# A change to a kernel

A Trainium2 kernel in Tile. Each change is traced through the code before it is run; then its result is given, and at the end why.

## The inputs

From the reference program:

~~~python
D_MODEL = 1024
BATCH = 1
SEQ = 512
DEPTH = 2
GRID_W = 64
NA_HEADS = 8
NA_HEAD_DIM = 64
NA_WIDTH = NA_HEADS * NA_HEAD_DIM
NA_ROWS = 8
NA_COLS = 16
Q_BLOCK_COLS = 16
KEY_BAND_COLS = Q_BLOCK_COLS + NA_COLS
N_COL_BLOCKS = GRID_W // Q_BLOCK_COLS
F_GROUPS = 4
F_GROUP_DIM = 128
F_WIDTH = F_GROUPS * F_GROUP_DIM
IN_COLS = 3 * NA_WIDTH + F_WIDTH + 2 * D_MODEL
D_FF = 2816
RMS_EPS = 1e-6
kernel_name = "hybrid_na_fnet_macaron_encoder"
_drawn_inputs = setup_inputs
def setup_inputs(seed: int = 0) -> dict:
    key = jax.random.key(seed)
    ks = jax.random.split(key, 20)
    L, D, F = DEPTH, D_MODEL, D_FF
    def w(k, shape, fan_in, mult=1.0):
        return jax.random.normal(k, shape, jnp.float32) * (mult * fan_in ** -0.5)
    def gain(k, shape):
        return 1.0 + 0.05 * jax.random.normal(k, shape, jnp.float32)
    return {
        "x": jax.random.normal(ks[0], (BATCH, SEQ, D), jnp.float32),
        "ffn1_norm": gain(ks[1], (L, D)),
        "ffn1_w_in": w(ks[2], (L, D, 2 * F), D),
        "ffn1_w_out": w(ks[3], (L, F, D), F),
        "mix_norm": gain(ks[4], (L, D)),
        "mix_w_in": w(ks[5], (L, D, IN_COLS), D),
        "mix_gate_bias": 0.1 * jax.random.normal(ks[6], (L, 2, D), jnp.float32),
        "na_rpb": 0.5 * jax.random.normal(ks[7], (L, NA_HEADS, 2 * NA_ROWS - 1, 2 * NA_COLS - 1), jnp.float32),
        "na_w_out": w(ks[8], (L, NA_WIDTH, D), NA_WIDTH),
        "f_w_out": w(ks[9], (L, F_WIDTH, D), F_WIDTH),
        "mix_w_o": w(ks[10], (L, D, D), D),
        "ffn2_norm": gain(ks[11], (L, D)),
        "ffn2_w_in": w(ks[12], (L, D, 2 * F), D),
        "ffn2_w_out": w(ks[13], (L, F, D), F),
        "final_norm": gain(ks[14], (D,)),
    }
def setup_inputs(seed=0):
    import zlib
    import numpy as np
    out = dict(_drawn_inputs(seed))
    spreads = {}
    factors = {'mix_gate_bias': 2.792}
    for name, (base, spread) in spreads.items():
        noise = np.random.default_rng([zlib.crc32(name.encode()), seed]).standard_normal(out[name].shape)
        drawn = base * np.exp(spread * noise) if base else spread * noise
        out[name] = __import__('jax').numpy.asarray(drawn.astype(out[name].dtype))
    for name, factor in factors.items():
        out[name] = (out[name] * factor).astype(out[name].dtype)
    return out
~~~

## The kernel

This version passes the check below. Parts that the changes do not touch are left out, as marked.

~~~python
from contextlib import ExitStack, nullcontext
import numpy as np
import concourse.bass as bass
import concourse.tile as tile
from concourse import mybir
from concourse._compat import with_exitstack
F32 = mybir.dt.float32
F32R = mybir.dt.float32r
BF16 = mybir.dt.bfloat16
I32 = mybir.dt.int32
AF = mybir.ActivationFunctionType
ALU = mybir.AluOpType
AX = mybir.AxisListType
P = 128
D = 1024
T = 512
# ... lines 17 to 22 left out
NH, DH = 8, 64
EPS = 1e-6
NEG = -1.0e30
WARM = 9
AHEAD = 2
# ... lines 28 to 77 left out
):
    nc = tc.nc
    V, S, G, PE = nc.vector, nc.scalar, nc.gpsimd, nc.tensor
    cp = ctx.enter_context(tc.tile_pool(name="cp", bufs=1))
    sp = ctx.enter_context(tc.tile_pool(name="sp", bufs=1))
    np_ = ctx.enter_context(tc.tile_pool(name="np", bufs=1))
    wp = ctx.enter_context(tc.tile_pool(name="wp", bufs=1))
# ... lines 85 to 88 left out
    def nm(s):
        uid[0] += 1
        return f"{s}_{uid[0]}"
    def slot(dt=F32, s="k", shape=(4, 256)):
        return kp.tile([P, *shape], dt, tag="k", name=nm(s), bufs=23)
    def hilo(s):
        t = slot(F32R, s, (2, T))
        return t[:, 0, :], t[:, 1, :]
    def bank(s="ps"):
        return pp.tile([P, T], F32, tag="ps", name=nm(s))
# ... lines 99 to 112 left out
    class Raw:
        def __init__(self, key, n=1024, plus=None):
            self.key, self.n, self.plus, self.t = key, n, plus, None
# ... lines 116 to 123 left out
    class Item:
        def __init__(self, raw, add=None, neg=False, stage=0, parts=1, pieces=1, then=None):
            self.raw, self.add, self.neg, self.stage, self.parts = raw, add, neg, stage, parts
            self.pieces, self.then = pieces, then
# ... lines 128 to 135 left out
        def prep(self, nxt):
            n = self.raw.n
            hi = wp.tile([P, 1024], F32R, tag="whi", name=nm("whi"), bufs=3)[:, 0:n]
            lo = wp.tile([P, 1024], F32R, tag="wlo", name=nm("wlo"), bufs=3)[:, 0:n]
            t = self.raw.t
            self.summed()
            if self.neg:
                S.activation(hi, t, AF.Copy, scale=-1.0)
                self.last = V.scalar_tensor_tensor(lo, t, -1.0, hi.bitcast(F32), ALU.mult, ALU.subtract)
            else:
                for c in range(0, n, n // self.parts):
                    cs = slice(c, c + n // self.parts)
                    S.activation(hi[:, cs], t[:, cs], AF.Copy)
                    if nxt:
                        nxt.summed()
                    self.last = V.tensor_tensor(lo[:, cs], t[:, cs], hi[:, cs].bitcast(F32), ALU.subtract)
            if self.then:
                G.dma_start(out=t, in_=wst[GRAN_AT[self.then]][:, 0:n], accum_op=ALU.add)
            self.out = (hi, lo)
# ... lines 155 to 216 left out
    class Stream:
        def __init__(self):
            self.items = stage_items()
            self.pos = self.loaded = self.prepped = 0
            self.stage = 0
            self.depth = FETCH
# ... lines 223 to 227 left out
        def prep(self, to):
            n = len(self.items)
            while self.prepped < min(to, n) and self.items[self.prepped].stage <= self.stage:
                self.fetch(self.prepped + self.depth)
                ahead = self.items[self.prepped + 1 : min(self.prepped + 2, self.loaded)]
                self.items[self.prepped].prep(ahead[0] if ahead else None)
                self.prepped += 1
# ... lines 235 to 239 left out
        def next(self, ahead=AHEAD):
            self.prep(self.pos + 1 + ahead)
            it = self.items[self.pos]
            self.pos += 1
            return it.out
    ws = Stream()
    raw_pool = [None]
    def mm3(ps, lh, ll, rh, rl, start, stop, again=False):
        PE.matmul(ps, lh, rh, start=start, stop=False, skip_group_check=again)
        PE.matmul(ps, lh, rl, start=False, stop=False, skip_group_check=again)
        PE.matmul(ps, ll, rh, start=False, stop=stop, skip_group_check=again)
    def split(hi, lo, src, scale=None):
        if scale is None:
            S.activation(hi, src, AF.Copy)
            V.tensor_tensor(lo, src, hi.bitcast(F32), ALU.subtract)
            return
        S.activation(hi, src, AF.Copy, scale=scale)
        V.scalar_tensor_tensor(lo, src, scale, hi.bitcast(F32), ALU.mult, ALU.subtract)
    def small(s, n=8):
        return sp.tile([P, 8], F32, tag=s, name=nm(s), bufs=2)[:, 0:n]
# ... lines 260 to 268 left out
    class Norm:
        def __init__(self, idx):
            self.idx = idx
            self.mix = idx % 3 == 1
            self.ssq = small("ssq")
            self.inv = {}
            self.raw = {}
            self.due = []
            self.h = [None, None]
            self.l = [None, None]
# ... lines 279 to 326 left out
        def inverse(self, tb, e, f):
            b = self.ssq[:, 4 + tb : 5 + tb]
            q, mh, r, t = small("sq", 1), small("mh", 1), small("inv", 1), small("rt", 1)
            self.inv[tb] = r
            S.activation(q, b, AF.Sqrt, scale=1.0 / D, bias=e)
            yield
            V.tensor_scalar(mh, b, -0.5 / D, f, ALU.mult, ALU.add)
            V.reciprocal(r, q)
            yield
            V.tensor_scalar(t, r, r, mh, ALU.mult, ALU.mult)
            V.tensor_scalar(r, t, 1.5, r, ALU.add, ALU.mult)
            yield
        def inverses(self, a):
            ms, q, r, t = small("ms", 2), small("sq", 2), small("r", 2), small("rt", 2)
            for b in range(2):
                self.inv[a + b] = r[:, b : b + 1]
            V.tensor_tensor(ms, self.ssq[:, a : a + 2], self.ssq[:, 4 + a : 6 + a], ALU.add)
            yield
            V.tensor_scalar(ms, ms, 1.0 / D, EPS, ALU.mult, ALU.add)
            S.activation(q, ms, AF.Sqrt)
            yield
            V.reciprocal(r, q)
            yield
            V.tensor_tensor(t, r, r, ALU.mult)
            yield
            V.scalar_tensor_tensor(t, t, -0.5, ms, ALU.mult, ALU.mult)
            yield
            V.scalar_tensor_tensor(r, t, 1.5, r, ALU.add, ALU.mult)
            yield
# ... lines 356 to 381 left out
        def spread(self, R):
# ... lines 383 to 385 left out
            src = bass.AP(tensor=row.tensor, offset=row.offset, ap=[[0, P], [1, T]])
            G.dma_start(out=R, in_=src)
    def late_low(parts, again=False):
        for ps, lh, ll, rh, _, start, _ in parts:
            PE.matmul(ps, lh, rh, start=start, stop=False, skip_group_check=again)
            PE.matmul(ps, ll, rh, start=False, stop=False, skip_group_check=again)
        for ps, lh, _, _, rl, _, stop in parts:
            PE.matmul(ps, lh, rl, start=False, stop=stop, skip_group_check=again)
    def product(ps, acts, kts, start, stop=True, again=False, hook=None, by_block=False, ahead=AHEAD):
        h, l, off = acts
        n = (len(kts) + 1) // 2
        def granule(i, w, b):
            res = []
# ... lines 399 to 420 left out
    def product_T(ps, acts, start):
        h, l, off = acts
        c = slice(off, off + 256)
        wh, wl = ws.next()
        for part in range(2):
            for m in range(2):
                to = ps[:, m * 256 : (m + 1) * 256]
                for k in range(4):
# ... lines 429 to 431 left out
                    else:
                        one = start and m == 0 and k == 0
                        PE.matmul(to, wh[:, z], h[:, k, c], start=one, stop=False, skip_group_check=True)
                        PE.matmul(to, wh[:, z], l[:, k, c], start=False, stop=False, skip_group_check=True)
# ... lines 436 to 438 left out
    def parts(src, s):
        h, l = slot(F32R, s + "h"), slot(F32R, s + "l")
        split(h, l, src)
        return h, l, 0
    K4 = list(range(4))
    def snap(ps):
        t = slot(F32, "sn", (2, T))
        for b in range(2):
            S.activation(t[:, b, :], ps[b], AF.Copy)
        return t
    def less(ps, t):
        for b in range(2):
            res = V.tensor_tensor(t[:, b, :], ps[b], t[:, b, :], ALU.subtract)
        return res
    def combos(norm, t4):
# ... lines 454 to 459 left out
        def combine(m):
            p, a, b, op = {
                5: ((0, 0), (0, 0), (0, 1), ALU.subtract),
                7: ((0, 1), (0, 1), (1, 1), ALU.subtract),
                6: ((0, 0), (1, 1), (0, 0), ALU.add),
                4: ((1, 0), (1, 0), (0, 0), ALU.subtract),
# ... lines 466 to 468 left out
            if m != 4 or not t4:
                acts[m] = (slot(F32R, f"t{m}h"), slot(F32R, f"t{m}l"), 0)
            h, l, _ = acts[m]
            S.activation(h, raw[p], AF.Copy)
            yield
            V.tensor_tensor(l, raw[p], h.bitcast(F32), ALU.subtract)
            yield
        return acts, combine
    def stage_ffn(norm, nxt, late):
        hx, lx = norm.h, norm.l
        at = {}
        def at_tile(h, j, c):
            if (h, j, c) not in at:
                at[h, j, c] = slot(F32, "at")
            return at[h, j, c]
        def to_at(a, j, f0, n):
            for q in range(0, n, 2):
                tr = bank("tr").rearrange("p (a b) -> p a b", a=2)
                for k in range(2):
                    for b in range(2):
                        PE.transpose(tr[:, k, b * P : (b + 1) * P], a[:, b, (q + k) * P : (q + k + 1) * P], ident)
                places = [PLACE[f0 + q + k] for k in range(2)]
                h, c, i = places[0]
                if places[1] == (h, c, i + 1):
                    S.activation(at_tile(h, j, c)[:, i : i + 2, :], tr, AF.Copy)
                else:
                    for k, (h, c, i) in enumerate(places):
                        S.activation(at_tile(h, j, c)[:, i, :], tr[:, k, :], AF.Copy)
# ... lines 497 to 500 left out
        def plain(kt, w, kk, js):
            wh, wl = w
            c = slice(kk * T, (kk + 1) * T)
            i, k = divmod(kt, 4)
            parts = []
            for j in js:
                for b in range(2):
                    t = slice((2 * j + b) * P, (2 * j + b + 1) * P)
                    parts.append((pcl[j][b], hx[i][:, k, t], lx[i][:, k, t], wh[:, c], wl[:, c], kt == 0, kt == DT - 1))
# ... lines 510 to 514 left out
        if first:
            for g in range(2):
                w = ws.next()
                for kk in range(2):
                    plain(2 * g + kk, w, kk, (0, 1))
            w2 = [ws.next(), ws.next()]
# ... lines 521 to 524 left out
            with tc.manual_schedule(engines={mybir.EngineType.DVE, mybir.EngineType.Activation}):
                b11, b12, b21, b22 = raw[0, 0], raw[0, 1], raw[1, 0], raw[1, 1]
                V.tensor_tensor(b11, b11, b12, ALU.subtract)
                V.tensor_tensor(b12, b12, b22, ALU.subtract)
# ... lines 529 to 533 left out
                V.tensor_tensor(b21, b21, b22, ALU.subtract)
                acts[6] = parts(b22, "t2")
                ws.prep(ws.pos + 3)
                norm.squares(0, 1)
                norm.squares(1, 1)
                split(*t4, b21)
        late_at = []
        def plain_out():
            for j in range(2):
                th = slot(F32, "th", (2, 256))
                for b in range(2):
                    c = 2 * j + b
                    S.activation(th[:, b, :], pcl[j][b][:, 0:256], AF.Tanh, scale=norm.rh[:, c : c + 1])
# ... lines 547 to 551 left out
                late_at.append((th, j, 0, 2))
        def settle_at():
            while late_at:
                to_at(*late_at.pop(0))
        def gate(g, j):
            th = slot(F32, "th", (2, T))
            for b in range(2):
                c = 2 * j + b
                S.activation(th[:, b, :], g[:, b, :], AF.Tanh, scale=norm.rh[:, c : c + 1])
# ... lines 561 to 568 left out
        def hl(src, c, s):
            n = len(CHUNK[0][c])
            h, l = slot(F32R, s + "h"), slot(F32R, s + "l")
            split(h[:, 0:n, :], l[:, 0:n, :], src)
# ... lines 573 to 576 left out
        def update(ps, i, j, sign, bs=(0, 1)):
# ... lines 578 to 581 left out
        for c in range(3):
            steps.append((1, c, lambda c=c: part(0, 0, c)))
        for c in range(3):
            steps.append((2, c, lambda c=c: part(1, 0, c)))
        for c in range(3):
            steps.append((5, c, lambda c=c: comb(part(0, 0, c), part(0, 0, c), part(0, 1, c), ALU.subtract)))
            steps.append((6, c, lambda c=c: comb(part(0, 0, c), part(0, 0, c), part(1, 1, c), ALU.add)))
            steps.append((7, c, lambda c=c: comb(part(0, 1, c), part(0, 1, c), part(1, 1, c), ALU.subtract)))
            steps.append((3, c, lambda c=c: part(1, 1, c)))
        for c in range(3):
            steps.append((4, c, lambda c=c: comb(part(1, 0, c), part(1, 0, c), part(0, 0, c), ALU.subtract)))
# ... lines 593 to 610 left out
        def half_gate(g, j):
            r = R[:, j * 256 : (j + 1) * 256].unsqueeze(1).to_broadcast([P, 2, 256])
            th = slot(F32, "th", (2, 256))
            V.tensor_tensor(g, g, r, ALU.mult)
            S.activation(th, g, AF.Tanh, scale=0.5)
# ... lines 616 to 620 left out
        def first_block():
            f0 = 2
            def snap_T(ps):
                t = slot(F32, "sn", (2, 256))
                S.activation(t, ps.rearrange("p (m t) -> p m t", m=2), AF.Copy)
                return t
            def less_T(ps, t):
                V.tensor_tensor(t, ps.rearrange("p (m t) -> p m t", m=2), t, ALU.subtract)
# ... lines 629 to 632 left out
            if len(norm.due) == 2:
                norm.quad(*norm.due.pop(0))
# ... lines 635 to 639 left out
            sb = snap(pb)
# ... lines 641 to 660 left out
            less(pa, sb)
# ... lines 662 to 666 left out
            times(z2, [sb[:, 0, :], sb[:, 1, :]], 1)
# ... lines 668 to 675 left out
            late_at.extend([(z2, 1, f0, 4), (z1, 0, f0, 4)])
        if not first:
            R = slot(F32, "R", (2, T))[:, 0, :]
            first_block()
        for jb in range(0 if first else 1, NB):
            f0 = 2 + 4 * jb
            if first and jb == 0:
                with tc.manual_schedule(engines={mybir.EngineType.DVE, mybir.EngineType.Activation}):
# ... lines 684 to 692 left out
                    sb = snap(pb)
                    norm.rstd()
            else:
                pa, pb, s1, sb = two(jb)
# ... lines 697 to 706 left out
            less(pa, sb)
# ... lines 708 to 710 left out
            times(z2, [sb[:, 0, :], sb[:, 1, :]], 1)
# ... lines 712 to 716 left out
            late_at += [(z2, 1, f0, 4), (z1, 0, f0, 4)]
        if late or nxt.mix:
            tc.keep_in_program_order(S.activation(small("sq", 1), ones, AF.Sqrt))
        ps = {}
        for i, (m, c, _) in enumerate(steps):
# ... lines 722 to 727 left out
            if m == 4 and c == 0 and nxt.mix:
                make(i + 2)
                ws.finish_stage()
                swap_pools(1)
            product(
                ps[key], made.pop(i), list(range(len(CHUNK[0][c]))), c == 0 and m in (1, 2, 3, 5, 7), c == 2,
# ... lines 734 to 737 left out
            if m == 4 and c == 0 and not late:
                with tc.manual_schedule(engines={mybir.EngineType.DVE, mybir.EngineType.Activation}):
# ... lines 740 to 750 left out
            if m == 4 and c == 0 and late:
                gf[0] = slot(F32, "gf", (D,))
# ... lines 753 to 774 left out
            elif late:
                with (
                    tc.issue_after(ws.items[-1].last.ins),
                    tc.manual_schedule(engines={mybir.EngineType.DVE, mybir.EngineType.Activation}),
                ):
                    ready = nxt.inverses(2)
                    next(ready)
                    gained(2, 0)
                    next(ready)
# ... lines 784 to 786 left out
                    scaled(nxt, 2)
                    update(ps[7], 1, 0, 1, (0,))
                    nxt.squares(1, 0, (0,))
                    root = [nxt.inverse(b, *nxt.terms(b)) for b in range(2)]
                    next(root[0])
                    gained(3, 0)
                    gained(3, 1)
                    scaled(nxt, 3)
                    update(ps[7], 1, 0, 1, (1,))
                    nxt.squares(1, 0, (1,))
                    next(root[1])
                    next(root[0])
                    gained(0, 0)
                    next(root[0])
                    gained(0, 1)
                    scaled(nxt, 0)
                    next(root[1])
                    next(root[1])
# ... lines 805 to 816 left out
    def gained(tb, i):
        if tb not in ob:
            ob[tb] = slot(F32, "o", (D,))
        o_, v, g, _ = half(tb, i)
        V.tensor_tensor(o_, v, g, ALU.mult)
    def scaled(norm, tb):
        o_, _, _, to = half(tb)
        S.activation(o_, o_, AF.Copy, scale=norm.inv[tb])
        nc.sync.dma_start(out=to, in_=o_)
    def whole(norm, tb, i):
        if tb not in ob:
            ob[tb] = slot(F32, "o", (D,))
        o_, v, g, to = half(tb, i)
        V.scalar_tensor_tensor(o_, v, norm.inv[tb], g, ALU.mult, ALU.mult)
        nc.sync.dma_start(out=to, in_=o_)
    def stage_mixer(l, norm, nxt):
# ... lines 833 to 839 stand in the diff
        xs = [(norm.h[i][:, k, :], norm.l[i][:, k, :]) for i in range(2) for k in range(4)]
        G.dma_start(out=ch, in_=chan)
        dfs, rots = [], []
        def constants():
            for _ in range(2):
                dfs.append(hilo("dft"))
            rt = slot(F32, "rot", (2, T))
            for hl in range(2):
                for c in range(2):
                    tc.keep_in_program_order(G.dma_start(out=dfs[c][hl], in_=dft[hl, c]))
# ... lines 850 to 858 stand in the diff
            def out():
                t = tmp(s="q")
                V.tensor_tensor(t, ps, R, ALU.mult)
                hi, lo = hilo("q")
                if scale is None:
                    S.activation(hi, t, AF.Copy)
                else:
                    S.activation(hi, t, AF.Copy, scale=scale)
                def rest():
                    if scale is None:
                        V.tensor_tensor(lo, t, hi.bitcast(F32), ALU.subtract)
                    else:
                        V.scalar_tensor_tensor(lo, t, scale, hi.bitcast(F32), ALU.mult, ALU.subtract)
                    return hi, lo
                return rest
            return out
# ... lines 875 to 881 stand in the diff
                        next(steps[m])
                step(5)
                def t1():
                    step(5, 2)
                    norm.squares(1, 0)
                pa = pair("A")
                product(pa, acts[1], K4, True, hook=t1)
                root = norm.rstd_steps()
                next(root)
                ws.items[ws.prepped + 1].summed()
                next(root)
                norm.spread(R)
                ws.prep(ws.pos + 3)
                low10 = norm.quad_high(*norm.due.pop(0))
                s1 = snap(pa)
                norm.low01()
                step(6, 2)
                pb = pair("B")
                product(pb, acts[5], K4, True, hook=low10)
                sb = snap(pb)
                S.activation(small("sq", 1), ones, AF.Exp)
                step(6)
                q0 = proj_T(DH**-0.5)
                step(7, 2)
                product(pa, acts[6], K4, False, again=True, hook=lambda: step(7))
                s2 = snap(pa)
                k0 = proj_T(None)
# ... lines 909 to 914 left out
                q1 = proj_T(DH**-0.5)
# ... lines 916 to 921 left out
                uh, ul = slot(F32R, "uh", (2, T)), slot(F32R, "ul", (2, T))
                S.activation(uh, s2, AF.Copy)
                q[1] = q1()
                norm.flip()
                product(pa, acts[7], K4, False, again=True, hook=lambda: V.tensor_tensor(ul, s2, uh.bitcast(F32), ALU.subtract))
                constants()
                S.activation(mir, mirror, AF.Copy)
                flipped = []
                for c in range(2):
                    pm = bank()
                    PE.matmul(pm, mir, uh[:, 1 - c, :], start=True, stop=False)
                    PE.matmul(pm, mir, ul[:, 1 - c, :], start=False, stop=True)
                    t = tmp(s="uf")
                    S.activation(t, pm, AF.Copy, scale=norm.rflip[:, c : c + 1])
                    flipped.append(t)
                less(pa, sb)
                k1 = proj_T(None)
                us, rest = [[], []], []
                for c in range(2):
                    for op in (ALU.add, ALU.subtract):
                        w = tmp(s="ue")
                        V.scalar_tensor_tensor(w, s1[:, c, :], norm.r[:, c : c + 1], flipped[c], ALU.mult, op)
                        hi, lo = hilo("u")
                        S.activation(hi, w, AF.Copy)
                        us[c].append((hi, lo))
                        rest.append((lo, w, hi))
# ... lines 948 to 969 stand in the diff
            for par in range(2):
                cs = slice(par * 256, (par + 1) * 256)
                for c in range(2):
# ... lines 973 to 1004 stand in the diff
        def proj_k(hp):
            k[hp] = proj_T(None)()()
        def bias_for(hp):
            bms[hp] = []
            for e in range(2):
                res = mp.tile([P, 3, 256], F32, tag="bm", name=nm("bm"), bufs=4)
                nc.sync.dma_start(out=res, in_=bias_in[(l * NH + 2 * hp + e)])
                bms[hp].append(res)
        def att_scores(i):
            hp, pr = divmod(i, 2)
            (qh, ql), (kh, kl) = q[hp], k[hp]
            ps = [bank(), bank()]
            for jj in range(2):
                j = 2 * pr + jj
                ks = slice(BAND[j] * 64, BAND[j] * 64 + 256)
                qs = slice(j * P, (j + 1) * P)
                for i, (a, b) in enumerate(((qh, kh), (qh, kl), (ql, kh))):
                    for e in range(2):
                        r = slice(64 * e, 64 * e + 64)
                        PE.matmul(
# ... lines 1025 to 1055 stand in the diff
                for e in range(2):
                    for c in range(2):
                        PE.transpose(
# ... lines 1059 to 1064 stand in the diff
                res.append((hi, lo))
            return res
        def att_out(i, p_):
            hp, pr = divmod(i, 2)
            po = bank()
            hs = slice(hp * P, (hp + 1) * P)
            for jj in range(2):
                ph, pl = p_[jj]
                for c in range(2):
                    vh, vl = vch[BAND[2 * pr + jj] + 2 * c]
                    cs = slice(c * 256, (c + 1) * 256)
                    mm3(po[:, jj * 256 : jj * 256 + 256], vh[:, hs], vl[:, hs], ph[:, cs], pl[:, cs], c == 0, c == 1)
            pv = po.rearrange("p (a e q) -> p a e q", a=2, e=2)
            oh, ol = [z[:, pr * 256 : pr * 256 + 256].rearrange("p (a q) -> p a q", a=2) for z in o[hp]]
# ... lines 1079 to 1085 stand in the diff
                att_out(i, pt_.pop(i))
        def att_next(hp):
            if hp:
                for i in (2 * hp - 2, 2 * hp - 1):
                    pt_[i] = att_trans(sc.pop(i))
            if hp < 4:
                ps = [att_scores(i) for i in (2 * hp, 2 * hp + 1)]
                for i, p in zip((2 * hp, 2 * hp + 1), ps):
                    sc[i] = att_probs(i, p)
        def rows_of(src, tb, w, kts=range(4), ps=None):
            ps = bank() if ps is None else ps
            t = slice(tb * P, (tb + 1) * P)
            for kt in kts:
                h_, l_ = src[kt]
                wh, wl = w[kt // 2]
                c = slice((kt % 2) * T, (kt % 2 + 1) * T)
                mm3(ps, h_[:, t], l_[:, t], wh[:, c], wl[:, c], kt == 0, kt == 3)
            return ps
        fs, ns = {}, {}
        def fill(src, to, i, w=None):
            ahead = w is not None
            w = w or [ws.next(), ws.next()]
            for tb in range(TB):
                if tb % 2 == 0:
                    to[i, tb // 2] = slot(F32, "fs", (2, T))
                    if ahead and tb == 0:
                        two = [rows_of(src, b, w, (0, 1, 2)) for b in range(2)]
                ps = rows_of(src, tb, w, (3,), two[tb]) if ahead and tb < 2 else rows_of(src, tb, w)
                S.activation(to[i, tb // 2][:, tb % 2, :], ps, AF.Copy)
                yield
        def gate_block(i, bias, acts, after):
            r = norm.r
            def arg(src, which, j):
                t = src if src is not None else slot(F32, "ga", (2, T))
                for b in range(2):
                    c = 2 * j + b
                    V.scalar_tensor_tensor(
                        t[:, b, :], pa[b] if src is None else t[:, b, :], r[:, c : c + 1],
                        bias[which][:, i * T : (i + 1) * T], ALU.mult, ALU.add,
                    )
                S.activation(t, t, AF.Tanh, scale=0.5)
# ... lines 1127 to 1130 left out
            def both(j):
                if j in done and (i, j) in ns:
                    V.tensor_tensor(fs[i, j], fs[i, j], ns[i, j], ALU.add)
                done.append(j)
# ... lines 1135 to 1144 left out
            for m in ORDER:
# ... lines 1146 to 1149 left out
                elif m == 5:
                    pb = pair("B")
                    product(pb, acts[5], K4, True)
                    sb = snap(pb)
                elif m == 6:
                    product(pa, acts[6], K4, False, again=True)
                    with tc.manual_schedule(engines={mybir.EngineType.Activation}):
# ... lines 1157 to 1162 left out
                elif m == 7:
                    product(pa, acts[7], K4, False, again=True)
                    less(pa, sb)
                    with_f(arg(sb, 1, 1), 1)
# ... lines 1167 to 1172 left out
                    with_f(arg(None, 1, 0), 0)
                if m in after:
                    after[m]()
            return ga if (i, 0) not in ns else [fs[i, 0], fs[i, 1]]
        def merge(i, ga, w, j):
            for b in range(2):
                ps = rows_of(o, 2 * j + b, w)
                g = ga[j][:, b, :]
                V.scalar_tensor_tensor(g, g, 1.0, ps, ALU.add, ALU.mult)
            V.tensor_tensor(ga[j], ga[j], fs[i, j], ALU.add)
        mq = {}
        def to_channels(i, ga, j):
            mq[i, j] = slot(F32, "mq")
            for q in range(2):
                tr = bank("tr").rearrange("p (a b) -> p a b", a=2)
                for k in range(2):
                    for b in range(2):
# ... lines 1190 to 1196 stand in the diff
        f_fill = f_rows()
# ... lines 1198 to 1226 stand in the diff
        bias_for(3)
        f_some(2)
        att_outs(1)
        f_some(1)
        B = {(i, j): [z[i].bitcast(F32)[:, :, j * 256 : (j + 1) * 256] for z in (hx, lx)] for i in range(2) for j in range(2)}
        def minus(p, q, s):
            t = [slot(F32, s), slot(F32, s)]
            for z in range(2):
                V.tensor_tensor(t[z], p[z], q[z], ALU.subtract)
                yield t
            V.tensor_tensor(t[0], t[0], t[1], ALU.add)
            yield t
        att_next(3)
        f_some(2)
        att_outs(2)
        f_some(1)
        first = minus(B[0, 0], B[0, 1], "t1")
        next(first)
        att_next(4)
        swap_pools(0)
        next(first)
        f_some(1)
        att_outs(3)
        t12, _ = next(first)
        ws.prep(ws.pos + 2)
        bias = []
        for which in range(2):
            b_ = slot(F32, "gb", (D,))
            src = bass.AP(tensor=gbias.tensor, offset=gbias.offset + (2 * l + which) * D, ap=[[0, P], [1, D]])
            nc.sync.dma_start(out=b_, in_=src)
            bias.append(b_)
        acts = {1: (hx[0], lx[0], 0), 2: (hx[1], lx[1], 0), 3: (hx[1], lx[1], 256), 4: (hx[0], lx[0], 256)}
        def high(src, s):
            h = slot(F32R, s + "h")
            S.activation(h, src, AF.Copy)
            return h
        def low(h, src, s):
            l_ = slot(F32R, s + "l")
            V.tensor_tensor(l_, src, h.bitcast(F32), ALU.subtract)
            return h, l_, 0
        with tc.manual_schedule(engines={mybir.EngineType.DVE, mybir.EngineType.Activation}):
            h1 = high(t12, "t1")
            ws.prep(ws.pos + 3)
            third = minus(B[0, 1], B[1, 1], "t3")
            next(third)
# ... lines 1272 to 1275 left out
            next(third)
            acts[6] = low(h2, t12, "t2")
            w = [ws.next(), ws.next()]
        for _ in fill(o, ns, 0, w):
            pass
        def behind_weights():
            return tc.issue_after(ws.items[ws.prepped - 1].last.ins)
        def third_parts():
            with behind_weights():
                t3, _ = next(third)
                h3 = high(t3, "t3")
                acts[7] = low(h3, t3, "t3")
        def fourth():
            with behind_weights():
                V.tensor_tensor(t12, B[1, 0][0], t12, ALU.subtract)
                V.tensor_tensor(t12, t12, B[1, 0][1], ALU.add)
                split(hx[0][:, :, 256:512], lx[0][:, :, 256:512], t12)
        ga0 = gate_block(0, bias, acts, {1: third_parts, 6: fourth})
        ga1 = gate_block(1, bias, acts, {5: lambda: to_channels(0, ga0, 1), 2: lambda: to_channels(0, ga0, 0)})
        m00, m01 = mq[0, 0], mq[0, 1]
        a1 = parts(m00, "m1")
        a5 = combo(m00, m00, m01, ALU.subtract, "m5")
        w = [ws.next(), ws.next()]
        merge(1, ga1, w, 1)
        merge(1, ga1, w, 0)
        pa = pair("wA")
        product(pa, a1, K4, True, hook=lambda: to_channels(1, ga1, 1))
# ... lines 1303 to 1311 left out
        V.tensor_tensor(m01, m01, m11, ALU.subtract)
# ... lines 1313 to 1316 left out
        with tc.manual_schedule(engines={mybir.EngineType.PE}):
            with tc.manual_schedule(engines={mybir.EngineType.DVE}):
                put(pc, 0, 0, 1, (0,))
                product(pa, a6, K4, False, again=True, ahead=1)
# ... lines 1321 to 1323 left out
                a4 = combo(m10, m10, m00, ALU.subtract, "m4")
# ... lines 1325 to 1331 left out
        product(pa, a4, K4, False, again=True, hook=lambda: nxt.quad(0, 1))
# ... lines 1333 to 1335 left out
    def put(ps, i, j, sign, bs=(0, 1)):
# ... lines 1337 to 1341 left out
    def ffn_raw(n):
        return scope_pool[0].tile([P, 1024], F32, tag="raw", name=nm("raw"), bufs=9)[:, 0:n]
    def mix_raw(n):
        return slot(F32, "raw", (1024,))
    scope_pool = [None]
    def swap_pools(kind, fetch=True):
# ... lines 1348 to 1350 left out
        name = nm("stage")
        scope_pool[0] = scope[0].enter_context(tc.tile_pool(name=name, bufs=1, reuse_waits="tile"))
# ... lines 1353 to 1357 left out
        if fetch:
            ws.enter(ws.stage + 1)
    S.dma_start(out=gn, in_=gains)
    swap_pools(0, False)
    norm = Norm(0)
    with tc.manual_schedule(engines={mybir.EngineType.SP}):
        for kts in ((0,), (1,), (2, 3), (4, 5), (6, 7)):
            src = slot(F32, "xt", (2, T))[:, 0 : len(kts), :]
            nc.sync.dma_start(out=src, in_=xtr[:, kts[0] : kts[-1] + 1, :])
            ws.fetch(kts[-1] // 2 + 1)
            for k, kt in enumerate(kts):
                norm.given(*divmod(kt, 4), src[:, k, :])
        ws.fetch(6)
# ... lines 1371 to 1373 left out
        ws.fetch(10)
# ... lines 1375 to 1377 left out
        norm, nxt = nxt, Norm(3 * l + 2)
        stage_mixer(l, norm, nxt)
        norm, nxt = nxt, Norm(3 * l + 3)
        stage_ffn(norm, nxt, l == L - 1)
        norm = nxt
# ... lines 1383 to 1391 left out
def _weights(g):
    wst = np.zeros((len(GRAN), P, 1024), np.float32)
    for l in range(L):
        for w in (1, 2):
# ... lines 1396 to 1406 left out
            for j in range(NB):
                c0 = 256 + T * j
                for i in range(2):
                    k1, k2 = (2 * i, 2 * i + 1), (4 + 2 * i, 5 + 2 * i)
                    for q, m, k in (("a", gate, k1), ("b", gate, k2), ("c", up, k1), ("d", up, k2)):
# ... lines 1412 to 1420 left out
        _, v, u, ga, gf = np.split(wi, [1024, 1536, 2048, 3072], axis=1)
        for i, z in enumerate(_qk_granules(wi)):
            wst[GRAN_AT[s, "qk", i]] = z
        def four(name, i, w1, c1, w2, c2):
            for z in range(2):
                k1, k2 = (2 * z, 2 * z + 1), (4 + 2 * z, 5 + 2 * z)
                for q, m, c, k in (("a", w1, c1, k1), ("b", w1, c1, k2), ("c", w2, c2, k1), ("d", w2, c2, k2)):
# ... lines 1428 to 1441 left out
def _bias(rpb):
    t = np.full((L * NH, P, 3, 256), NEG, np.float32)
# ... lines 1444 to 1446 left out
    for cls, j in ((0, 0), (1, 1), (2, 3)):
# ... lines 1448 to 1452 left out
        t[:, :, cls, :] = np.where(ok, tables[:, dr, dc], np.float32(NEG))
    return t
def _constants():
# ... lines 1456 to 1465 left out
    hi = _round12(full)
    dft = np.stack([hi, full - hi]).reshape(2, 2, P, T)
# ... lines 1468 to 1471 left out
    return dft, chan, np.eye(P, dtype=np.float32), rot
def kernel(**inputs):
# ... lines 1474 to 1486 left out
    bias = _bias(g["na_rpb"])
# ... lines 1488 to 1490 left out
    arrays = dict(xin=xin, xtr=xtr, wst=wst, gains=gains, gfin=gfin, gbias=gbias, bias=bias, dft=dft, chan=chan, ident=ident, rot=rot)
# ... lines 1492 to 1500 left out
~~~

## The check

Each version is built for the chip and then run in the instruction-level simulator with its race detector on. The run must end, and the outputs must be finite and agree with the reference within bounds. A version can fail by a data race, a semaphore race, a deadlock, NaN or inf, wrong values, a read of memory that it has not written, or a refusal by the build. The simulator fills memory that was never written with NaN and refuses most reads of bytes that still belong to an earlier tile. Tile gives a tile its slot at its first write; tiles of one tag take their slots in the order in which the code first writes them, while other ready work may be reordered; a deadlock over slots is found when the kernel is built.

## Change 1, to the kernel above

~~~diff
--- before.py
+++ after.py
@@ -833,7 +833,7 @@
         mp = mix_pool[0]
         mir = mp.tile([P, P], F32R, tag="mir", name=nm("mir"), bufs=1)
         def tmp(dt=F32, s="x"):
-            return mp.tile([P, T], dt, tag="tmp", name=nm(s), bufs=8)
+            return mp.tile([P, T], dt, tag="tmp", name=nm(s), bufs=11)
         ch = mp.tile([P, 2, 2, P], F32R, tag="ch", name=nm("ch"), bufs=1)
         R = mp.tile([P, T], F32, tag="R", name=nm("R"), bufs=1)
         hx, lx = norm.h, norm.l
@@ -850,9 +850,9 @@
                 src = bass.AP(tensor=rot.tensor, offset=rot.offset + hl * T, ap=[[0, P], [1, T]])
                 rots.append(rt[:, hl, :])
                 tc.keep_in_program_order(G.dma_start(out=rots[hl], in_=src))
-        def proj_T(scale):
+        def proj_T(scale, ahead=AHEAD):
             ps = bank()
-            wh, wl = ws.next()
+            wh, wl = ws.next(ahead)
             for kt in range(DT):
                 c = slice(kt * P, (kt + 1) * P)
                 mm3(ps, wh[:, c], wl[:, c], *xs[kt], kt == 0, kt == DT - 1)
@@ -875,7 +875,7 @@
         def proj_UV():
             acts, combine = combos(norm, None)
             ws.depth = 8
-            with tc.manual_schedule(engines={mybir.EngineType.DVE, mybir.EngineType.Activation}):
+            if True:
                 steps = {m: combine(m) for m in (5, 6, 7, 4)}
                 def step(m, n=1):
                     for _ in range(n):
@@ -948,22 +948,9 @@
                         if len(rest) > 1:
                             l_, w_, h_ = rest.pop(0)
                             V.tensor_tensor(l_, w_, h_.bitcast(F32), ALU.subtract)
-                vt = [None] * 4
-                def v_out(c, src):
-                    t = vt[c] = slot(F32R, "v", (2, T))
-                    split(t[:, 0, :], t[:, 1, :], src, norm.r[:, c : c + 1])
                 product(pa, acts[4], K4, False, again=True)
-                l_, w_, h_ = rest.pop(0)
-                V.tensor_tensor(l_, w_, h_.bitcast(F32), ALU.subtract)
-                k1 = k1()
-                v_out(2, sb[:, 0, :])
-                k[1] = k1()
-                v_out(3, sb[:, 1, :])
             ws.depth = FETCH
-            for b in range(2):
-                v_out(b, pa[b])
-            return us, vt
-        bt, yf = [], []
+            return us, rest[0], k1, [pa[0], pa[1], sb[:, 0, :], sb[:, 1, :]]
         def four_pos(g):
             ps = bank()
             gs = slice(g * P, (g + 1) * P)
@@ -973,32 +960,49 @@
                     uh, ul = u[c][par]
                     dh, dl = dfs[c]
                     mm3(ps[:, cs], uh[:, gs], ul[:, gs], dh[:, cs], dl[:, cs], c == 0, c == 1)
+            return ps
+        def rotated(ps, hook=None):
             m1, m2, b_ = tmp(s="m1"), tmp(s="m2"), tmp(s="bt")
             V.tensor_tensor(m1, ps, rots[0], ALU.mult)
             V.tensor_tensor(m2, ps, rots[1], ALU.mult)
+            if hook:
+                hook()
             V.tensor_tensor(b_[:, 0:256], m1[:, 0:256], m2[:, 256:512], ALU.add)
             V.tensor_tensor(b_[:, 256:512], m1[:, 256:512], m2[:, 0:256], ALU.subtract)
-            hi, lo = hilo("b")
-            split(hi, lo, b_)
-            bt.append((hi, lo))
-        def four_ch(g):
-            bh, bl = bt[g]
+            return b_
+        def high_of(t, s):
+            hi, lo = hilo(s)
+            S.activation(hi, t, AF.Copy)
+            def low_of():
+                V.tensor_tensor(lo, t, hi.bitcast(F32), ALU.subtract)
+                return hi, lo
+            return low_of
+        def four_ch(b):
+            bh, bl = b
             p1, p2 = bank(), bank()
             mm3(p1[:, 0:258], ch[:, 0, 0, :], ch[:, 0, 1, :], bh[:, 0:258], bl[:, 0:258], True, True)
             mm3(p2[:, 0:256], ch[:, 1, 0, :], ch[:, 1, 1, :], bh[:, 256:512], bl[:, 256:512], True, True)
+            return p1, p2
+        def four_q(p2):
             qs = tmp(s="fq")
             V.memset(qs[:, 0:1], 0.0)
             S.activation(qs[:, 1:256], p2[:, 1:256], AF.Copy)
+            return qs
+        def four_y(p1, qs):
             y = tmp(s="fy")
             V.tensor_tensor(y[:, 0:256], p1[:, 0:256], qs[:, 0:256], ALU.subtract)
             V.tensor_copy(y[:, 256:257], p1[:, 256:257])
             V.tensor_tensor(y[:, 511:256:-1], p1[:, 1:256], qs[:, 1:256], ALU.add)
+            return y
+        def four_high(y):
             hi, lo = hilo("y")
             yv = y.rearrange("p (r b c) -> p b r c", r=8, b=8)
             hv = hi.rearrange("p (b r c) -> p b r c", b=8, r=8)
             S.activation(hv, yv, AF.Copy)
-            V.tensor_tensor(lo.rearrange("p (b r c) -> p b r c", b=8, r=8), yv, hv.bitcast(F32), ALU.subtract)
-            yf.append((hi, lo))
+            def low_of():
+                V.tensor_tensor(lo.rearrange("p (b r c) -> p b r c", b=8, r=8), yv, hv.bitcast(F32), ALU.subtract)
+                return hi, lo
+            return low_of
         o, q, k, bms = [], {}, {}, {}
         def proj_q(hp):
             q[hp] = proj_T(DH**-0.5)()()
@@ -1025,31 +1029,42 @@
                             ps[e][:, jj * 256 : (jj + 1) * 256], a[r, qs], b[r, ks], start=i == 0, stop=i == 2
                         )
             return ps
-        def att_probs(i, ps):
-            hp, pr = divmod(i, 2)
-            s_ = [tmp(s="s"), tmp(s="s")]
-            nmx = sp.tile([P, 4], F32, tag="nmx", name=nm("nmx"), bufs=4)
-            sm = sp.tile([P, 4], F32, tag="sm", name=nm("sm"), bufs=4)
-            rs = sp.tile([P, 4], F32, tag="rs", name=nm("rs"), bufs=4)
-            for e in range(2):
+        class Probs:
+            def __init__(self, i, ps):
+                self.i, self.ps, self.s = i, ps, [tmp(s="s"), tmp(s="s")]
+                self.nmx, self.sm, self.rs = [
+                    sp.tile([P, 4], F32, tag=t, name=nm(t), bufs=4) for t in ("nmx", "sm", "rs")
+                ]
+            def maxes(self, e):
+                hp, pr = divmod(self.i, 2)
                 for jj in range(2):
                     c, z = slice(jj * 256, (jj + 1) * 256), 2 * e + jj
                     V.tensor_tensor_reduce(
-                        s_[e][:, c], ps[e][:, c], bms[hp][e][:, pr + jj, :], -1.0, -NEG, ALU.add, ALU.min, nmx[:, z : z + 1]
+                        self.s[e][:, c], self.ps[e][:, c], bms[hp][e][:, pr + jj, :], -1.0, -NEG, ALU.add, ALU.min,
+                        self.nmx[:, z : z + 1],
                     )
-            for e in range(2):
+            def exps(self, e):
                 for jj in range(2):
                     c, z = slice(jj * 256, (jj + 1) * 256), 2 * e + jj
-                    S.activation(
-                        s_[e][:, c], s_[e][:, c], AF.Exp, scale=-1.0, bias=nmx[:, z : z + 1], accum_out=sm[:, z : z + 1]
-                    )
-                V.reciprocal(rs[:, 2 * e : 2 * e + 2], sm[:, 2 * e : 2 * e + 2])
-            for e in range(2):
+                    t = self.s[e][:, c]
+                    S.activation(t, t, AF.Exp, scale=-1.0, bias=self.nmx[:, z : z + 1], accum_out=self.sm[:, z : z + 1])
+            def inverse(self, e):
+                V.reciprocal(self.rs[:, 2 * e : 2 * e + 2], self.sm[:, 2 * e : 2 * e + 2])
+            def scaled(self, e):
                 for jj in range(2):
                     c, z = slice(jj * 256, (jj + 1) * 256), 2 * e + jj
-                    S.activation(s_[e][:, c], s_[e][:, c], AF.Copy, scale=rs[:, z : z + 1])
-            return s_
-        def att_trans(s_):
+                    S.activation(self.s[e][:, c], self.s[e][:, c], AF.Copy, scale=self.rs[:, z : z + 1])
+        def att_probs(i, ps):
+            p_ = Probs(i, ps)
+            for e in range(2):
+                p_.maxes(e)
+            for e in range(2):
+                p_.exps(e)
+                p_.inverse(e)
+            for e in range(2):
+                p_.scaled(e)
+            return p_.s
+        def transposed(s_):
             res = []
             for jj in range(2):
                 pt = bank()
@@ -1059,6 +1074,11 @@
                             pt[:, (2 * c + e) * P : (2 * c + e + 1) * P],
                             s_[e][:, jj * 256 + c * P : jj * 256 + (c + 1) * P], ident,
                         )
+                res.append(pt)
+            return res
+        def att_trans(s_):
+            res = []
+            for pt in transposed(s_):
                 hi, lo = hilo("p")
                 with tc.high_priority():
                     split(hi, lo, pt)
@@ -1079,7 +1099,6 @@
             for e in range(2):
                 r = slice(64 * e, 64 * e + 64)
                 split(oh[r], ol[r], pv[r, :, e, :])
-        sc, pt_ = {}, {}
         def att_outs(hp):
             o.append(hilo("o"))
             for i in (2 * hp, 2 * hp + 1):
@@ -1190,7 +1209,7 @@
                         d = (2 * q + k) * P
                         PE.transpose(tr[:, k, b * P : (b + 1) * P], ga[j][:, b, d : d + P], ident)
                 S.activation(mq[i, j][:, 2 * q : 2 * q + 2, :], tr, AF.Copy)
-        u, vt = proj_UV()
+        yf = []
         def f_rows():
             for i in range(2):
                 yield from fill(yf, fs, i)
@@ -1198,29 +1217,119 @@
         def f_some(n):
             for _ in range(n):
                 next(f_fill)
-        for g in range(4):
-            four_pos(g)
-        proj_q(2)
-        bias_for(0)
-        vs = []
-        for s in range(3):
-            t = slot(F32R, "vs", (2, T))
-            nc.sync.dma_start(out=t[0:64].bitcast(F32), in_=vt[s][64:128].bitcast(F32))
-            nc.sync.dma_start(out=t[64:128].bitcast(F32), in_=vt[s + 1][0:64].bitcast(F32))
-            vs.append(t)
-        vch = {i: (t[:, 0, :], t[:, 1, :]) for i, t in ((0, vt[0]), (1, vs[0]), (2, vt[1]), (3, vs[1]), (4, vt[2]), (5, vs[2]), (6, vt[3]))}
-        att_next(0)
-        bias_for(1)
-        proj_k(2)
-        with tc.high_priority():
-            four_ch(0)
-            four_ch(1)
-        proj_q(3)
-        four_ch(2)
-        four_ch(3)
-        att_next(1)
+        vt = [None] * 4
+        with tc.manual_schedule(engines={mybir.EngineType.DVE, mybir.EngineType.Activation}):
+            u, (ul_, uw, uh_), k1, vsrc = proj_UV()
+            def v_high(b):
+                vt[b] = slot(F32R, "v", (2, T))
+                S.activation(vt[b][:, 0, :], vsrc[b], AF.Copy, scale=norm.r[:, b : b + 1])
+            def v_low(b):
+                V.scalar_tensor_tensor(
+                    vt[b][:, 1, :], vsrc[b], norm.r[:, b : b + 1], vt[b][:, 0, :].bitcast(F32), ALU.mult, ALU.subtract
+                )
+            with tc.manual_schedule(engines={mybir.EngineType.PE}):
+                fp = [four_pos(0), four_pos(1)]
+                bias_for(0)
+                V.tensor_tensor(ul_, uw, uh_.bitcast(F32), ALU.subtract)
+                v_high(0)
+                v_high(1)
+                k1 = k1()
+                bt = [rotated(fp[0])]
+                v_high(2)
+                v_high(3)
+                bh = [high_of(bt[0], "b")]
+                bt.append(rotated(fp[1]))
+                bh.append(high_of(bt[1], "b"))
+                k[1] = k1()
+                b_ = [bh[0](), bh[1]()]
+                q2 = proj_T(DH**-0.5)
+                v_low(0)
+                v_low(1)
+                p0, p1 = [Probs(i, att_scores(i)) for i in range(2)]
+                q2 = q2()
+                k2 = proj_T(None, 1)
+                p0.maxes(0)
+                p0.maxes(1)
+                p0.exps(0)
+                p1.maxes(0)
+                p0.inverse(0)
+                p0.exps(1)
+                p1.maxes(1)
+                p0.inverse(1)
+                p0.scaled(0)
+                p0.scaled(1)
+                q[2] = q2()
+                v_low(2)
+                v_low(3)
+                vs = []
+                for s in range(3):
+                    t = slot(F32R, "vs", (2, T))
+                    nc.sync.dma_start(out=t[0:64].bitcast(F32), in_=vt[s][64:128].bitcast(F32))
+                    nc.sync.dma_start(out=t[64:128].bitcast(F32), in_=vt[s + 1][0:64].bitcast(F32))
+                    vs.append(t)
+                bias_for(1)
+                f0, f1 = four_ch(b_[0]), four_ch(b_[1])
+                g0, g1 = four_q(f0[1]), four_q(f1[1])
+                k2 = k2()
+                y0 = four_y(f0[0], g0)
+                p1.exps(0)
+                p1.exps(1)
+                y1 = four_y(f1[0], g1)
+                y0 = four_high(y0)
+                y1 = four_high(y1)
+                fp = [four_pos(2), four_pos(3)]
+                def inverses():
+                    p1.inverse(0)
+                    p1.inverse(1)
+                bt = [rotated(fp[0], inverses)]
+                p1.scaled(0)
+                p1.scaled(1)
+                q3 = proj_T(DH**-0.5, 0)
+                bh = [high_of(bt[0], "b")]
+                bt.append(rotated(fp[1]))
+                ts = transposed(p0.s) + transposed(p1.s)
+                bh.append(high_of(bt[1], "b"))
+                q3 = q3()
+                ws.prep(ws.pos + 1)
+                ph = [high_of(t, "p") for t in ts]
+                ph = [h() for h in ph]
+                pt_ = {0: ph[0:2], 1: ph[2:4]}
+                p2, p3 = [Probs(i, att_scores(i)) for i in (2, 3)]
+                k3 = proj_T(None, 1)
+                p2.maxes(0)
+                p2.maxes(1)
+                p2.exps(0)
+                p2.exps(1)
+                b_ = [bh[0]()]
+                p3.maxes(0)
+                p2.inverse(0)
+                p2.inverse(1)
+                p3.maxes(1)
+                b_.append(bh[1]())
+                p2.scaled(0)
+                p2.scaled(1)
+                yf += [y0(), y1()]
+                f0, f1 = four_ch(b_[0]), four_ch(b_[1])
+                g0, g1 = four_q(f0[1]), four_q(f1[1])
+                k3 = k3()
+                y0 = four_y(f0[0], g0)
+                p3.exps(0)
+                y1 = four_y(f1[0], g1)
+                y0 = four_high(y0)
+                yf.append(y0())
+                y1 = four_high(y1)
+                p3.exps(1)
+                yf.append(y1())
+                k[2] = k2()
+                q[3] = q3()
+                p3.inverse(0)
+                p3.inverse(1)
+                p3.scaled(0)
+                p3.scaled(1)
+                k[3] = k3()
+                sc = {2: p2.s, 3: p3.s}
+                vch = {i: (t[:, 0, :], t[:, 1, :]) for i, t in ((0, vt[0]), (1, vs[0]), (2, vt[1]), (3, vs[1]), (4, vt[2]), (5, vs[2]), (6, vt[3]))}
         bias_for(2)
-        proj_k(3)
         att_outs(0)
         f_some(1)
         att_next(2)
~~~

### Trace

1. Hunks in order.
   - `tmp`: tag "tmp" in the mix pool, bufs 8 to 11.
   - `proj_T`: new `ahead` argument, passed to `ws.next`.
   - `proj_UV`: its own manual schedule becomes `if True:`.
   - Tail of `proj_UV`: the last low of `rest`, `k1()` and the four `v_out` are removed; it returns `us, rest[0], k1, [pa[0], pa[1], sb[:, 0, :], sb[:, 1, :]]`.
   - `four_pos` returns its bank; `rotated`, `high_of`, `four_ch`, `four_q`, `four_y`, `four_high` are split out.
   - `att_probs` becomes class `Probs`; `transposed` is split from `att_trans`.
   - `sc, pt_ = {}, {}` is removed, and `yf = []` is moved.
   - The attention and Fourier sequence is rewritten under manual schedules for DVE, Activation and PE.

2. Size of "tmp". [P, 512] F32 is 2048 bytes per partition, so three more buffers add 6144 bytes. The other pool sizes are partly left out, so no total can be formed. Nothing is concluded from this.

3. Can PSUM banks deadlock in the fixed PE order? The test is whether, in code order, every new bank finds one whose last reader is already emitted.
   - After `proj_UV`: `pa[0]`, `pa[1]` and the bank of k1 are live, 3.
   - `four_pos(0)`, `four_pos(1)`: 5. `k1 = k1()` reads its bank for the last time: 4. Two `rotated`: 2. q2: 3. `v_low(0)`, `v_low(1)` end `pa`: 1.
   - Two `att_scores`: 5. `q2()`: 4. k2: 5. Four `maxes`: 1. Two `four_ch`: 5. Two `four_q`: 3. `k2()`: 2. Two `four_y`: 0.
   - `four_pos(2)`, `four_pos(3)`: 2, then first `rotated`: 1, q3: 2, second `rotated` happens before the transposes: 1, four transposes: 5, `q3()`: 4, the lows of `ph`: 0. `att_scores(2)` and `(3)`: 4, k3: 5, maxes: 1, `four_ch` twice: 5, and down to 0.
   The peak is 5. The Trainium skill's PSUM page gives 8 banks of 2 KiB, so this count shows no cycle if the pool has all eight; the pool's own line is left out.

4. Can "tmp" deadlock with 11? At entry only `uw` is live. Worst stretch: p0 and p1 hold 4, the t of k2 holds 1 until `k[2] = k2()`, y0 and y1 hold 2: 7. The first `rotated` adds m1, m2, b_: 10, leaving 8. The second makes 11, leaving 9. The `transposed` calls on p0 and p1 read their four tiles: 5. The t of q3: 6. p2 and p3: 10. The lows of bt give 8, the lows of y give 6. g0, g1, the t of k3: 9; y0: 10; g0 ends: 9; y1: 10. The peak is 11 and bufs is 11. The new constant fits exactly, so this suspicion closes.

5. Weight slots. "whi" and "wlo" have 3 buffers. `ws.next(2)` preps items pos to pos+2, so the newest needs the slot of pos-1, whose matmuls are already emitted. With ahead 1 or 0 less is prepared. `ws.prep(ws.pos + 1)` after q3 prepares one item. None of these waits on a later emission.

6. The removed low. `rest` is filled as `rest.append((lo, w, hi))` for each c and op, and directly after it comes:
   `if len(rest) > 1:` / `l_, w_, h_ = rest.pop(0)` / `V.tensor_tensor(l_, w_, h_.bitcast(F32), ALU.subtract)`.
   Trips by hand:
   - c=0 add: length 1, no pop.
   - c=0 subtract: length 2, the low of (0, add) is written.
   - c=1 add: the low of (0, subtract) is written.
   - c=1 subtract: the low of (1, add) is written, and (1, subtract) stays.
   Before the change `l_, w_, h_ = rest.pop(0)` after `product(pa, acts[4], ...)` wrote that last one, and `four_pos` came later. Now it is returned as `rest[0]` and unpacked as `(ul_, uw, uh_)`.

7. Who writes `ul_` before its first read? The new order is:
   `fp = [four_pos(0), four_pos(1)]`
   `bias_for(0)`
   `V.tensor_tensor(ul_, uw, uh_.bitcast(F32), ALU.subtract)`
   `four_pos(0)` runs par 0 then par 1, c 0 then 1. At par=1, c=1 it takes `uh, ul = u[c][par]`, which is `us[1][1]`, the pair appended by c=1 subtract. It calls `mm3(ps[:, cs], uh[:, gs], ul[:, gs], dh[:, cs], dl[:, cs], ...)`, and `mm3` includes `PE.matmul(ps, ll, rh, ...)` with ll = `ul[:, 0:128]`. `four_pos(1)` reads columns 128 to 255 in the same way. Both are emitted before the only write of `ul_`.

8. Could some earlier write cover these bytes? `hilo("u")` takes `t = slot(F32R, s, (2, T))` and returns `t[:, 0, :], t[:, 1, :]`. The tile obtains its slot with the write of hi, `S.activation(hi, w, AF.Copy)`, which covers only `t[:, 0, :]`. The low half `t[:, 1, :]`, 2048 bytes per partition, has no writer before the matmul.

9. Could Tile move the subtraction ahead? Dependencies follow the traced accesses: the matmul's read is traced first and the DVE write second, so the write must wait for the read. Inside the PE and DVE manual schedules each engine's own order is fixed as well. The read therefore comes first on every schedule, and it is ordered with the write, so it is no data race.

10. What does the read meet? The slot is one of the 23 with tag "k", a ring used all through the first FFN stage and `proj_UV`, so the half most likely holds an older tile's bytes; otherwise it was never written. The simulator refuses the first kind and fills the second with NaN.

11. Remaining places, briefly.
   - `vt[b]`: `v_high` writes half 0 and `v_low` half 1; all eight are emitted before the "vs" DMAs, so both halves are ready.
   - `q[0]`, `q[1]` and `k[0]` belong to `proj_UV`, partly in left-out lines. `k[1]` is set before use by `att_scores(2)`, and `att_scores(0)`, `(1)` use head pair 0.
   - `bt`: both lows are made by `b_ = [bh[0](), bh[1]()]` before `four_ch`. In the second round `bh[0]()` and `bh[1]()` also precede `four_ch`.
   - `sm` and `rs`: `p0.inverse(0)` follows `p0.exps(0)`, and `p0.inverse(1)` follows `p0.exps(1)`. `inverses` in the hook follows both `p1.exps`.
   - `pt_` is bound before `att_outs(0)` and `sc` before `att_next(2)`.
   - GpSimd gets no new PSUM operand; each evacuation is on Scalar or Vector.
   - The live count of tag "k" in the manual block includes raw weights whose fetch depth is left out, so a cycle there can be neither shown nor excluded. A space refusal or slot cycle would be met earlier, at the build, but no printed line shows one.

12. Weighing. The bank, tmp and weight-slot counts close. The certain fault is the read of `ul_` in `four_pos(0)` and `four_pos(1)` before its subtraction. It does not depend on timing. The forecast is a refused read of bytes that this tile has not written, at the par=1, c=1 low matmul of `four_pos(0)`; NaN is the weaker alternative if the bytes were never used, and a build failure over "k" slots or space is the remaining risk.

Verdict before the run: it reads memory that it has not written, or goes out of bounds (chance of passing: 3 in 100).

### Result

The version read memory that it had not written, or went out of bounds.

~~~text
RuntimeError: Attempt to read data for sbuf tensor u_653_3387 (id: 571) accessed memory that's potentially conflicting with
  - raw_596_3115 (line 93, id: 521)
~~~

## Trying a fix

Steps 7, 8 and 10 found this. `u_653_3387` (id 571) is a `hilo("u")` tile whose low half is unwritten; `raw_596_3115` (id 521) is the older "k" tile, made at line 93 by `slot`. The subtraction into `ul_` must precede both `four_pos` calls.

~~~diff
--- before.py
+++ after.py
@@ -1229,7 +1229,7 @@
                 )
             with tc.manual_schedule(engines={mybir.EngineType.PE}):
+                V.tensor_tensor(ul_, uw, uh_.bitcast(F32), ALU.subtract)
                 fp = [four_pos(0), four_pos(1)]
                 bias_for(0)
-                V.tensor_tensor(ul_, uw, uh_.bitcast(F32), ALU.subtract)
                 v_high(0)
                 v_high(1)
~~~

With the subtraction traced first, the low matmuls of `four_pos(0)` and `four_pos(1)` wait for it, so all four `u` pairs are complete. The move adds no tile and no PSUM bank; its inputs `uw` and `uh_` are written inside `proj_UV`. Later lows precede their readers. The remaining risk is a second fault behind this one, such as a cycle over "k" slots, whose full count rests on left-out lines; the build having got this far makes it unlikely. Chance of passing: 90 in 100.

The patched version passed the check.

The pass confirms the ordering fault and shows no second one; the patched version was not run on a chip. The patch cures it: the low half now has its producer before its first readers. It gives up only the order in which those readers ran ahead of the subtraction, and keeps the rest of the change. The open question about "k" slots is closed by the pass. The printed lines show no other place to mend.

## Why change 1 failed

The deciding rule is that Tile orders a read and a write of the same bytes as they are traced, so a producer emitted after its reader cannot serve it; the refusal of bytes of an earlier tile comes from the stated check. Before change 1 the last low was written inside `proj_UV`, after the last `product`. A chip would be harmed too (not run): by the code it would sum leftover data into `ps`.

The trace in hindsight. The forecast was right. Steps 6 and 7 decided it, and step 8 ruled out another writer. One intermediate count in step 4 is false: "p2 and p3: 10" is never reached, because `b_ = [bh[0]()]` ends the first `bt` tile before `p3.maxes(0)` first writes a tile of p3, so that stretch tops out at 9 and then falls to 8. The slip does not touch the verdict, and the recount gives the same peaks: 5 banks in step 3, 11 "tmp" tiles in step 4.

Step 10 guessed between older bytes and unwritten ones; the message settles it with a raw tile. Steps 2, 3 and 11 left space, the PSUM pool's line and the "k" fetch depth open. The build did finish, and the patched version keeps `bufs=11` and the same bank order and passes, so none of these stopped it. The exact first matmul in step 12 remains likely.

To carry over. When a refactor moves a deferred write out of a function and leaves it to the caller, check that the caller emits it before the first instruction that reads those bytes. A write to one part of a tile, such as the high half here, does not cover the rest of it.
